# A change to a kernel

A Trainium2 kernel in raw Bass. Each change is traced through the code before it is run; then its result is given, and at the end why.

## The inputs

From the reference program:

~~~python
D_MODEL = 1024
BATCH = 1
SEQ = 256
DEPTH = 2
N_A = DEPTH // 2
N_B = DEPTH - N_A
D_FF = 2816
D_RNN = 1280
N_GATE_BLOCKS = 5
GATE_BW = D_RNN // N_GATE_BLOCKS
CONV_WIDTH = 4
LRU_C = 8.0
N_HEADS = 16
HEAD_DIM = D_MODEL // N_HEADS
DILATION_PAIRS = ((128, 1), (512, 4), (2048, 16))
N_GROUPS = len(DILATION_PAIRS)
DEEPNORM_ALPHA = float((2 * DEPTH) ** 0.25)
DEEPNORM_BETA = float((8 * DEPTH) ** -0.25)
LN_EPS = 1e-5
NEG_INF = -1e30
N_META = 16
CHUNK = 128
PAD = (-N_META) % CHUNK
RET_HEADS = 4
RET_DK = 48
RET_DV = 96
RET_QK = RET_HEADS * RET_DK
RET_W = RET_HEADS * RET_DV
POOL_WINDOWS = (2, 4, 8, 16)
POOL_GROUP = 64
POOL_W = len(POOL_WINDOWS) * POOL_GROUP
FOX_HEADS = 6
FOX_DH = 64
FOX_W = FOX_HEADS * FOX_DH
D_MIX = RET_W + POOL_W + FOX_W
IN_SPLITS = (RET_QK, RET_QK, RET_W, RET_W, POOL_W, FOX_W, FOX_W, FOX_W, FOX_HEADS)
D_IN = sum(IN_SPLITS)
D_FF_2 = -(-8 * D_MODEL // (3 * 256)) * 256
ROPE_BASE = 10000.0
NEG_INF_2 = -1e30
def setup_inputs(seed=0):
    out = dict(first_inputs(seed))
    for name, value in second_inputs(seed + 1).items():
        if name != "x":
            out[name + "_2"] = value
    return out
def setup_inputs(seed=0):
    import zlib
    import numpy as np
    out = dict(_drawn_inputs(seed))
    spreads = {}
    factors = {'rg_conv_b': 5.294,
     'rg_gate_b': 8.0,
     'ln_emb_g_2': 5.212,
     'ln_emb_b_2': 5.05,
     'ret_gn_g_2': 8.0,
     'ln1_g_2': 3.87,
     'ln1_b_2': 3.765,
     'ln2_g_2': 4.111,
     'ln2_b_2': 3.903}
    for name, (base, spread) in spreads.items():
        noise = np.random.default_rng([zlib.crc32(name.encode()), seed]).standard_normal(out[name].shape)
        drawn = base * np.exp(spread * noise) if base else spread * noise
        out[name] = __import__('jax').numpy.asarray(drawn.astype(out[name].dtype))
    for name, factor in factors.items():
        out[name] = (out[name] * factor).astype(out[name].dtype)
    return out
~~~

## The kernel

This version passes the check below. Parts that the changes do not touch are left out, as marked.

~~~python
import numpy as np
import concourse.bass as bass
from concourse import mybir
P = 128
D = 1024
KD = D // P
SEQ = 256
META = 16
TOK = SEQ + META
FF = 2816
KF = FF // P
HALF_F = KF // 2
RNN = 1280
KR = RNN // P
GATE_BLOCKS = 5
RG_ORDER = ([("u", m) for m in range(3)] + [x for b in range(3) for x in (("u", 2 * b + 3), ("u", 2 * b + 4), ("gate", b))]
            + [("u", 9), ("gate", 3), ("y", 0), ("gate", 4)] + [("y", m) for m in range(1, KR)])
U_BEHIND = {("u", 2): (0,), ("u", 3): (1,), ("u", 4): (2,), ("u", 5): (3,), ("u", 6): (4, 5), ("u", 7): (6,), ("u", 8): (7,),
            ("u", 9): (8,), ("gate", 3): (9,)}
RG_VECTOR = [("y", m) for m in range(1, 6)]
H_PARTS = ((0, 5), (5, 8), (8, 10))
CONV = 4
HEADS = 16
GROUPS = 3
PAIRS = HEADS // 2
HD = 64
DILATIONS = ((128, 1), (512, 4), (2048, 16))
SCORES = P + SEQ
RET_HEADS, RET_DK, RET_DV = 4, 48, 96
HALF_DK = RET_DK // 2
POOL_WINDOWS = (2, 4, 8, 16)
POOL_PAD = max(POOL_WINDOWS)
FOX_HEADS, FOX_W = 6, 384
LOGIT_ROW = RET_DV
LOGIT_ROWS = 2 * FOX_HEADS
LAYERS_2 = 2
ALPHA = float(4.0 ** 0.25)
LN_EPS = 1e-5
SLOTS = 4
FIRST = 2
AHEAD = 2
CHUNK = HALF_F * P
QT = (112, 96, 64)
QT_AT = (0, 112, 208)
KEY_COLS = tuple(TOK - a for a in QT_AT)
KEY_AT = (0, TOK, TOK + KEY_COLS[1])
KEYS_ALL = sum(KEY_COLS)
FOX_COLS = tuple(a + n for a, n in zip(QT_AT, QT))
FOX_AT = (0, FOX_COLS[0], FOX_COLS[0] + FOX_COLS[1])
FOX_SCORES = sum(FOX_COLS)
MIX_K = RET_HEADS + 2 + 3
WIN_TILES = 22
ROT0, VR0, GATE0, POOL0, FOX0 = 0, 4, 7, 11, 13
N_LN = 11
C_G, C_B = 0, N_LN * KD
C_CW = 2 * N_LN * KD
C_CB = C_CW + CONV * KR
C_GB = C_CB + KR
C_LAM = C_GB + 2 * KR
C_GN = C_LAM + KR
C_PS = C_GN + LAYERS_2 * RET_HEADS
C_BF = C_PS + LAYERS_2 * 2
N_PAR = C_BF + LAYERS_2
B_EXP = 0
B_SEL = B_EXP + RET_HEADS * P
B_ONE = B_SEL + FOX_HEADS * P
B_COS = B_ONE + TOK
B_SIN = B_COS + TOK
B_DEC = B_SIN + TOK
B_MASK = B_DEC + RET_HEADS * KEYS_ALL
B_CNT = B_MASK + FOX_SCORES
B_HEAD = B_CNT + 2 * TOK
B_LO = B_HEAD + RET_HEADS * RET_HEADS
N_B = B_LO + 1
class Stage:
    def __init__(self, name, chunks, tiles, units):
        self.name, self.chunks, self.tiles, self.units = name, chunks, tiles, units
        self.cols = tiles * P
        self.n0 = self.u0 = 0
# ... lines 80 to 96 left out
def build(nc, x_in, meta_in, par_in, con_in, bias_in, con2_in, poolw_in, weights, out):
    fp32, fp32r = mybir.dt.float32, mybir.dt.float32r
    ALU, ACT = mybir.AluOpType, mybir.ActivationFunctionType
    AX = mybir.AxisListType
# ... lines 101 to 104 left out
    slab = nc.sbuf_tensor("slab", [P, slab_bytes // 4], fp32)
    slab.__enter__()
    cursor = [first]
    def place(name, free, dtype=fp32):
        t = nc.alloc_sbuf_tensor_at(name, [P, *free], dtype, offset=cursor[0])
        cursor[0] += -(-4 * int(np.prod(free)) // 32) * 32
        assert cursor[0] <= first + slab_bytes, name
        return t
    raw = [place(f"raw{i}", [CHUNK]) for i in range(SLOTS)]
    whi = [place(f"whi{i}", [CHUNK], fp32r) for i in range(SLOTS)]
    wlo = [place(f"wlo{i}", [CHUNK], fp32r) for i in range(SLOTS)]
    x_hi = place("x_hi", [KD, TOK], fp32r)
    x_lo = place("x_lo", [KD, TOK], fp32r)
    ax = place("ax", [KD, TOK])
# ... lines 119 to 122 left out
    hhi_at = cursor[0]
    h_hi = place("h_hi", [KF, TOK], fp32r)
    hlo_at = cursor[0]
    h_lo = place("h_lo", [KF, TOK], fp32r)
# ... lines 127 to 197 left out
    psum = nc.psum_tensor("psum", [P, 8, 512], fp32)
    ps = psum.__enter__()
    sems = []
    def sem(name):
        s = nc.semaphore(name)
        sems.append(s)
        return s.__enter__()
# ... lines 205 to 296 left out
    block = block_guard.__enter__()
    def steps(eng, count, body, start=0, done=0):
        full = (count - AHEAD) // SLOTS
        for s in range(SLOTS * done, SLOTS * start):
            body(s // SLOTS, s % SLOTS)
        if full - start > 1:
            with eng.Fori(start, full) as i:
                for j in range(SLOTS):
                    body(i, j)
        else:
            full = start
        for s in range(SLOTS * full, count):
            body(s // SLOTS, s % SLOTS)
    def at(st, i, j):
        return SLOTS * i + (st.n0 + j), (st.n0 + j) % SLOTS, i + (st.n0 + j) // SLOTS
    def ahead(st, i, j):
        cols = st.cols
        if isinstance(i, int) and SLOTS * i + j + AHEAD >= st.chunks:
            if st.next is None:
                return None
            cols = st.next.cols
        return *at(st, i, j + AHEAD), cols
    def early_split(st, i, j):
        return (st.name == "o" or st.name.startswith("mixo")) and isinstance(i, int) and SLOTS * i + j < 2
# ... lines 321 to 336 left out
    tokens = {st.name: SEQ if st.n0 < by_name["mix0"].n0 or st.n0 > by_name["mix1"].n0 else TOK for st in stages}
    h_at = lambda st: META if st.name == "mixo1" else 0
    token_starts = lambda T: [tok0(T) + min(t * P, T - P) for t in range(-(-T // P))]
    two_banks = lambda s: s % 2
    norm_stages = [x[0] for x in norms if x[0] != "emb"]
    behind_norm = {a.next.name for a in stages if a.name in norm_no and a.next}
    acc = lambda bank, T: ps[:, bank, 0:T]
    h_base = [KF * f for f in range(6)]
    @block.sync
    def _(sp):
        def load(st, i, j, first=False):
            n, slot, _ = at(st, i, j)
            if not first:
                sp.wait_ge(w_lo_done, n - SLOTS + 1)
            sp.dma_start(raw[slot][:, 0:st.cols], weights[st.name][SLOTS * i + j]).then_inc(raw_landed[slot], 16)
        for st in stages:
            start = 0
            if st.n0 == 0:
                for j in range(SLOTS):
                    load(st, 0, j, first=True)
                    if j < 2:
                        half = slice(KD // 2 * j, KD // 2 * (j + 1))
                        sp.dma_start(r[:, half, META:TOK], x_in[:, half, :]).then_inc(x_landed[j], 16)
                    if j == 1:
                        sp.dma_start(par[:, :], par_in).then_inc(par_landed, 16)
                sp.dma_start(con[:, :], con_in).then_inc(inputs_in, 16)
                sp.dma_start(r[:, :, 0:META], meta_in).then_inc(inputs_in, 16)
                start = 1
            if st.name == "in1":
# ... lines 366 to 384 left out
        for k in range(KD):
            sp.wait_ge(y_done, KD + k + 1)
            sp.dma_start(out[:, k, :], r[:, k, META:TOK]).then_inc(out_landed, 16)
        sp.wait_ge(out_landed, 16 * KD)
    @block.tensor
    def _(pe):
        def products(slot, tile, hi, lo, bank, T, start, stop, rows=P):
            w = slice(tile * P, (tile + 1) * P)
            nc.tensor.matmul(acc(bank, T), whi[slot][0:rows, w], hi, start=start, stop=False)
            nc.tensor.matmul(acc(bank, T), whi[slot][0:rows, w], lo, start=False, stop=False)
            return nc.tensor.matmul(acc(bank, T), wlo[slot][0:rows, w], hi, start=False, stop=stop)
        def x_tile(k, T):
            return x_hi[:, k, tok0(T):TOK], x_lo[:, k, tok0(T):TOK]
        def from_x(st, i, j, bank, behind, arriving=False):
            T = tokens[st.name]
            n, slot, _ = at(st, i, j)
            pe.wait_ge(acc_free, behind)
            pe.wait_ge(w_lo_done, n + 1)
            for k in range(KD):
                if arriving:
                    pe.wait_ge(x_ready, k + 1)
                last = products(slot, k, *x_tile(k, T), bank, T, k == 0, k == KD - 1)
            last.then_inc(chunk_used, 1)
        def first_chunks(st):
            T = tokens[st.name]
            pe.wait_ge(w_lo_done, st.n0 + FIRST)
            for k in range(KD):
                pe.wait_ge(x_ready, KD * x_of[st.name] + k + 1)
                for j in range(FIRST):
                    last = products((st.n0 + j) % SLOTS, k, *x_tile(k, T), j, T, k == 0, k == KD - 1)
                    if k == KD - 1:
                        last.then_inc(chunk_used, 1)
        def all_from_x(st, behind):
            pe.wait_ge(acc_free, st.u0)
            if st.n0:
                first_chunks(st)
            else:
                for j in range(FIRST):
                    from_x(st, 0, j, j, st.u0, arriving=True)
            for j in range(FIRST, SLOTS):
                from_x(st, 0, j, j, behind(0, j))
            steps(pe, st.chunks, lambda i, j: from_x(st, i, j, j, behind(i, j)), start=1, done=1)
        def from_h(st, i, j, tiles, ready=None, begun=None):
            first = isinstance(i, int) and i == 0
            todo = [k for k in range(tiles) if not (begun and first and j < 2 and k in begun)]
            if len(todo) == tiles:
                pe.wait_ge(acc_free, SLOTS * i + (st.u0 + j - 3))
                pe.wait_ge(w_lo_done, at(st, i, j)[0] + 1)
            for n, k in enumerate(todo):
                if ready and j == 0 and first:
                    ready(k)
                last = h_products(st, i, j, k, len(todo) == tiles and n == 0, n == len(todo) - 1)
            last.then_inc(chunk_used, 1)
            shift(st, i, j)
        def h_products(st, i, j, k, start, stop):
            T = tokens[st.name]
            t = slice(h_at(st), h_at(st) + T)
            rows = RET_DV if st.name.startswith("mixo") and k < RET_HEADS else P
            return products(at(st, i, j)[1], k, h_hi[0:rows, k, t], h_lo[0:rows, k, t], j, T, start, stop, rows)
        def begin(st, j, k):
            if k == 0:
                pe.wait_ge(acc_free, st.u0)
                pe.wait_ge(w_lo_done, st.n0 + j + 1)
            h_products(st, 0, j, k, k == 0, False)
        def keep_warm(count):
            for _ in range(count):
                nc.tensor.matmul(acc(7, SEQ), h_hi[:, 0, 0:P], h_hi[:, 0, 0:SEQ], start=True, stop=True)
        def shift(st, i, j):
            if isinstance(i, int) and i == 0 and j == (2 if st.chunks == 2 * KD else 1):
                T = tokens[st.name]
                pe.wait_ge(inputs_in, 32)
                pe.wait_ge(acc_free, st.u0 + 1)
                nc.tensor.matmul(acc(7, T), ones_d, r[:, 0, tok0(T):TOK], start=True, stop=True).then_inc(shift_done, 1)
        def ffn(f):
            st = by_name[f"in{f}"]
            all_from_x(st, lambda i, j: 2 * i + (st.u0 + j // 2 - 1))
            so = by_name[f"out{f}"]
            T = tokens[so.name]
            def half(i, j):
                n, slot, _ = at(so, i, j)
                if j % 2 == 0:
                    pe.wait_ge(acc_free, 2 * i + (so.u0 + j // 2 - 1))
                pe.wait_ge(w_lo_done, n + 1)
                for t in range(HALF_F):
                    k = (j % 2) * HALF_F + t
                    if t == 0 or k >= KF - 2:
                        pe.wait_ge(h_ready, h_base[f] + (HALF_F if k == 0 else KF - 2 if t == 0 else k + 1))
                    last = products(slot, t, h_hi[:, k, 0:T], h_lo[:, k, 0:T], j // 2, T, k == 0, k == KF - 1)
                last.then_inc(chunk_used, 1)
                shift(so, i, j)
            steps(pe, so.chunks, half, start=1)
        def layer_norm(name):
            n = norm_no[name]
            T = norms[n][1]
            t = slice(tok0(T), TOK)
            starts = token_starts(T)
            started = []
            def means(tile, first=False, last=False):
                return nc.tensor.matmul(acc(4, T), ones_d, tile[:, t], start=first, stop=last)
            def token_means(tile, col, last=False):
                for m, c in enumerate(starts):
                    ins = nc.tensor.matmul(ps[:, 5, col + m:col + m + 1], tile[:, c:c + P], ones_d[:, 0:1],
                                           start=not started, stop=last and m == len(starts) - 1, skip_group_check=True)
                    started.append(1)
                return ins
            if name == "emb":
                pe.wait_ge(xc_done, 4 * n)
                for k in range(KD):
                    pe.wait_ge(y_done, k + 1)
                    ins = means(r[:, k, :], k == 0, k == KD - 1)
                ins.then_inc(mean_done, 1)
                pe.wait_ge(emb_squares, 1)
                ins = token_means(sums[:, 1, :], 4, True)
            else:
                pe.wait_ge(sums_done, norm_stages.index(name) + 1)
                means(sums[:, 0, :], first=True)
                token_means(sums[:, 0, :], 0)
                token_means(sums[:, 1, :], 4)
                pe.wait_ge(acc_free, by_name[name].u0 + by_name[name].units)
                means(r[:, KD - 1, :], last=True).then_inc(mean_done, 1)
                token_means(r[:, KD - 1, :], 0)
                pe.wait_ge(sq_done, KD * (n + 1))
                ins = token_means(sq[:, KD - 1, :], 4, True)
            ins.then_inc(stat_done, 1)
            keep_warm(6)
            pe.wait_ge(rstd_done, n + 1)
            for m, c in enumerate(starts):
                ins = nc.tensor.matmul(ps[:, 6, c - starts[0]:c - starts[0] + P], rstd_t[:, m:m + 1].broadcast_to([P, P]),
                                       ident, start=True, stop=True)
            ins.then_inc(spread, 1)
            keep_warm(12)
        def recurrent():
            st, so = by_name["rg"], by_name["rg_out"]
            pe.wait_ge(acc_free, st.u0)
            first_chunks(st)
            dense = [s for s, (kind, _) in enumerate(RG_ORDER) if kind != "gate"]
            for s in range(FIRST, st.chunks):
                kind, b = RG_ORDER[s]
                i, j = s // SLOTS, s % SLOTS
                if kind != "gate":
                    c = dense.index(s)
                    from_x(st, i, j, c % 4, st.u0 + (dense[c - 4] + 1 if c >= 4 else 0))
                    continue
                n, slot, _ = at(st, i, j)
                pe.wait_ge(w_lo_done, n + 1)
                if b:
                    pe.wait_ge(acc_free, st.u0 + RG_ORDER.index(("gate", b - 1)) + 1)
                pe.wait_ge(u_ready, 2 * b + 2)
                for m in range(4):
                    for k in range(2):
                        c = KR + 2 * b + k
                        last = products(slot, 2 * m + k, h_hi[:, c, 0:SEQ], h_lo[:, c, 0:SEQ], 4 + m, SEQ, k == 0, k == 1)
                last.then_inc(chunk_used, 1)
            pe.wait_ge(rg_ready, 1)
            early = range(*H_PARTS[0])
            for j in range(2):
                for k in early:
                    begin(so, j, k)
            def ready(k):
                for n, (first, _) in enumerate(H_PARTS):
                    if k == first:
                        pe.wait_ge(rg_ready, n + 1)
            steps(pe, so.chunks, lambda i, j: from_h(so, i, j, KR, ready=ready, begun=early))
        def keys_values():
            st = by_name["kv"]
            all_from_x(st, lambda i, j: SLOTS * i + (st.u0 + j - 3))
            pe.wait_ge(acc_free, st.u0 + st.units)
            for t in range(2):
                for m in range(KD):
                    last = nc.tensor.transpose(ps[:, 4 + 2 * t + m // 4, (m % 4) * P:(m % 4 + 1) * P],
                                               sq[:, m, t * P:(t + 1) * P], ident)
            last.then_inc(vT_done, 1)
        def attention():
            st = by_name["q"]
            pe.wait_ge(acc_free, st.u0)
            pe.wait_ge(v_copied, 4)
            def query(s):
                if s == 0:
                    first_chunks(st)
                if s >= FIRST:
                    from_x(st, s // SLOTS, s % SLOTS, two_banks(s), st.u0 + s - 1)
            def scores(a):
                hp, rows = a // 2, slice(HD * (a % 2), HD * (a % 2 + 1))
                pe.wait_ge(acc_free, st.u0 + GROUPS * (hp + 1))
                if a:
                    pe.wait_ge(biased, a)
                for g in range(GROUPS):
                    nc.tensor.matmul(ps[:, 2 + g, 0:P], qT[rows, hp % 2, g, 0:P], kT[rows, hp, 0:P], start=True, stop=True)
                    last = nc.tensor.matmul(ps[:, 2 + g, P:SCORES], qT[rows, hp % 2, g, P:SEQ], kT[rows, hp, :],
                                            start=True, stop=True)
                last.then_inc(scored, 1)
            def transposed(a):
                pe.wait_ge(probs_ready, a + 1)
                if a:
                    pe.wait_ge(pT_copied, a)
                for n in range(SCORES // P):
                    last = nc.tensor.transpose(ps[:, 5, n * P:(n + 1) * P], s_at[:, a % 2, 0, n * P:(n + 1) * P], ident)
                last.then_inc(pT_done, 1)
            def values(a):
                hp, e = a // 2, a % 2
                o = ps[HD * e:HD * (e + 1), 6 + hp % 2, :]
                pe.wait_ge(pT_copied, a + 1)
                if hp >= 2:
                    pe.wait_ge(at_ready, hp - 1)
                col = slice(HD * a, HD * (a + 1))
                nc.tensor.matmul(o[:, 0:SEQ], v_tok[:, 0, col], pT[:, a % 2, 0:SEQ], start=True, stop=False)
                nc.tensor.matmul(o[:, P:SEQ], v_tok[:, 1, col], pT[:, a % 2, SEQ:SEQ + P],
                                 start=False, stop=True).then_inc(pv_done, 1)
            so, early = by_name["o"], range(PAIRS - 2)
            for hp in range(PAIRS + 2):
# ... lines 595 to 624 left out
        def hybrid(l):
# ... lines 626 to 629 left out
            def tile(s):
                if s == 0:
                    first_chunks(st)
                if s >= FIRST:
                    from_x(st, s // SLOTS, s % SLOTS, two_banks(s), st.u0 + s - 1)
            def token_tiles(t):
                return slice(QT_AT[t], QT_AT[t] + QT[t])
            score_bank = lambda h: 2 if h % 2 == 0 else 6
            def fox_scores(h):
# ... lines 639 to 649 left out
                for q, (bank, c) in enumerate(((b, 0), (b, FOX_AT[1]), (b + 1, 0))):
                    n = FOX_COLS[q]
                    o = ps[0:QT[q], bank, c:c + n]
                    nc.tensor.matmul(o, qf[rows, h // 2, token_tiles(q)], kf[rows, h // 2, 0:n], start=True, stop=False)
                    parts = slice(LOGIT_ROW, LOGIT_ROW + LOGIT_ROWS)
                    last = nc.tensor.matmul(o, sel_r[parts, h * P:h * P + QT[q]], c_parts[parts, 0:n], start=False, stop=True)
                last.then_inc(scored, 1)
            def fox_transposed(h):
                pe.wait_ge(probs_ready, HEADS + f0 + h + 1)
                pe.wait_ge(pT_copied, HEADS + f0 + h)
                b = h % 3
                for k in range(3):
                    for q in range(k, 3):
                        to, c = KEY_AT[k] + QT_AT[q] - QT_AT[k], FOX_AT[q] + QT_AT[k]
                        last = nc.tensor.transpose(ps[0:QT[k], 4, to:to + QT[q]], s_fox[0:QT[q], b, c:c + QT[k]],
                                                   con[0:QT[q], 0:QT[q]])
                last.then_inc(pT_done, 1)
            def by_values(o, v, col, weights_t):
                for k in range(3):
                    last = nc.tensor.matmul(o[:, QT_AT[k]:TOK], v[0:QT[k], k, col],
                                            weights_t[0:QT[k], KEY_AT[k]:KEY_AT[k] + KEY_COLS[k]], start=k == 0, stop=k == 2)
                return last
            def fox_values(h):
                o = ps[HD * (h % 2):HD * (h % 2 + 1), 5, :]
                pe.wait_ge(pT_copied, HEADS + f0 + h + 1)
                pe.wait_ge(at_ready, PAIRS + 3 * l + h // 2)
                by_values(o, vf_tok, slice(HD * h, HD * (h + 1)), pT_fox[:, h % 2, :]).then_inc(pv_done, 1)
            def transposes(src, tiles, dst_bank):
                for t in range(3):
                    for m in range(tiles):
                        last = nc.tensor.transpose(ps[0:QT[t], dst_bank[t][0], dst_bank[t][1] + m * P:dst_bank[t][1] + (m + 1) * P],
                                                   src[:, m, token_tiles(t)], ident)
                return last
            vT_bank = (5, 6, 7)
            out_bank = (4, 5, 6, 7)
            def ret_scores(h):
# ... lines 686 to 691 left out
                for k in range(3):
                    o = ps[0:QT[k], 2 + h % 2, KEY_AT[k]:KEY_AT[k] + KEY_COLS[k]]
                    for half in range(2):
                        last = nc.tensor.matmul(o, rot[rows, 2 + half, token_tiles(k)], rot[rows, half, QT_AT[k]:TOK],
                                                start=half == 0, stop=half == 1)
                last.then_inc(ret_s, 1)
            def ret_values(h):
                n = RET_HEADS * l + h
                pe.wait_ge(ret_d, n + 1)
                if h == 0:
                    pe.wait_ge(vt2_copied, 2 * l + 1)
                o = ps[0:RET_DV, out_bank[h], :]
                by_values(o, vr_tok, slice(RET_DV * h, RET_DV * (h + 1)), s_fox[:, h % 2, 0:KEYS_ALL]).then_inc(ret_o, 1)
            def ret_means(h):
                pe.wait_ge(ret_osb, RET_HEADS * l + h + 1)
                nc.tensor.matmul(ps[0:RET_DV, out_bank[h], 0:TOK], ones_head[0:RET_DV, 0:RET_DV], osb[0:RET_DV, h, :],
                                 start=True, stop=True).then_inc(ret_mean, 1)
            def ret_variance(h):
                pe.wait_ge(ret_sq, RET_HEADS * l + h + 1)
                heads = con2[0:RET_DV, B_HEAD + RET_HEADS * h:B_HEAD + RET_HEADS * (h + 1)]
                nc.tensor.matmul(ps[0:RET_HEADS, 2, 0:TOK], heads, sqh[0:RET_DV, h % 2, :],
                                 start=h == 0, stop=h == RET_HEADS - 1).then_inc(ret_var, 1)
            def ret_spread(h):
                pe.wait_ge(ret_rstd, l + 1)
                nc.tensor.matmul(ps[0:RET_DV, out_bank[h], 0:TOK], con2[0:RET_HEADS, B_EXP + h * P:B_EXP + h * P + RET_DV],
                                 std4[0:RET_HEADS, :], start=True, stop=True).then_inc(ret_bc, 1)
            def pool_products():
                pe.wait_ge(pool_done, l + 1)
                pe.wait_ge(ret_std, l + 1)
                for m in range(2):
                    last = nc.tensor.matmul(acc(2 + m, TOK), poolw[:, l, m, :], w_b[:, m, POOL_PAD:], start=True, stop=True)
                last.then_inc(pool_mm, 1)
            for s in range(WIN_TILES):
# ... lines 725 to 745 left out
            def begin_output(tiles):
                for j, k in tiles:
                    begin(so, j, k)
# ... lines 749 to 773 left out
        for _ in range(8):
            nc.tensor.matmul(acc(7, SEQ), sums[:, 0, 0:P], sums[:, 0, 0:SEQ], start=True, stop=True)
        ffn(0)
        layer_norm("out0")
# ... lines 778 to 795 left out
    def _(act):
        own = [0]
        def link(ins):
            own[0] += 1
            ins.then_inc(act_step, 1)
            act.wait_ge(act_step, own[0])
        def round_chunk(n, slot, rnd, cols, count=1):
            act.wait_ge(raw_landed[slot], 16 * rnd + 16)
            if not isinstance(n, int) or n >= SLOTS:
                act.wait_ge(chunk_used, n - SLOTS + 1)
            nc.scalar.activation(whi[slot][:, 0:cols], raw[slot][:, 0:cols], ACT.Copy).then_inc(w_hi_done, count)
        def next_chunk(st, i, j, count=1):
            a = ahead(st, i, j)
            if a:
                round_chunk(*a, count)
        def round_ahead(st, i, j, count=1):
            if early_split(st, i, j):
                return
            if st.name in behind_norm and isinstance(i, int) and i == 0:
                if j < 2:
                    next_chunk(st, i, j + 2)
                n, t = last_norm
                for k in range((0, 0, 2, 5)[j], (0, 2, 5, KD)[j]):
                    nc.scalar.activation(ax[:, k, t], r[:, k, t], ACT.Identity, scale=ALPHA,
                                         bias=ab[:, KD * n + k:KD * n + k + 1]).then_inc(ax_done, 1)
            else:
                next_chunk(st, i, j, count)
        last_norm = []
        def before_norm(st):
            nc.scalar.activation(spare[:, :], eps[:, :], ACT.Sqrt)
            if st.next:
                round_chunk(*ahead(st.next, 0, 0))
        def start():
            round_chunk(0, 0, 0, stages[0].cols)
            for k in range(KD):
                act.wait_ge(x_landed[k // (KD // 2)], 16)
                nc.scalar.activation(x_hi[:, k, META:TOK], r[:, k, META:TOK], ACT.Copy).then_inc(x_hi_done, 1)
                if k == 1:
                    round_chunk(1, 1, 0, stages[0].cols)
            act.wait_ge(par_landed, 16)
            nc.scalar.activation(ab[:, :], par[:, C_B:C_B + N_LN * KD], ACT.Copy, scale=ALPHA)
            link(nc.scalar.activation(lser[:, 0, :], par[:, C_LAM:C_LAM + KR], ACT.Abs))
            nc.scalar.activation(lser[:, 1, :], lser[:, 0, :], ACT.Exp, scale=-1.0).then_inc(ser_e, 1)
        def first_ax(half):
            for k in range(KD // 2 * half, KD // 2 * (half + 1)):
                nc.scalar.activation(ax[:, k, META:TOK], r[:, k, META:TOK], ACT.Copy, scale=ALPHA).then_inc(ax_done, 1)
        def ffn(f):
            st = by_name[f"in{f}"]
            T = tokens[st.name]
            def step(i, j):
                round_ahead(st, i, j)
                if f == 0 and isinstance(i, int) and i and j % 2:
                    first_ax(j // 2)
                if j % 2 == 0:
                    p = 2 * i + j // 2
                    act.wait_ge(chunk_used, SLOTS * i + (st.n0 + j + 1))
                    act.wait_ge(acc_free, 2 * i + (st.u0 + j // 2 - 1))
                    nc.scalar.activation(sgate[:, j // 2, 0:T], acc(j, T), ACT.Silu).then_inc(gate_done, 1)
            steps(act, st.chunks, step, start=1)
            so = by_name[f"out{f}"]
            def out_step(i, j):
                round_ahead(so, i, j)
                if j % 2:
                    if isinstance(i, int) and SLOTS * i + j == so.chunks - 1:
                        before_norm(so)
                    square(so, 2 * i, j // 2)
            steps(act, so.chunks, out_step, start=1)
        def square(st, i, j):
            T = tokens[st.name]
            t = slice(tok0(T), TOK)
            if isinstance(i, int) and i + j == 0:
                return
            if isinstance(i, int) and i + j == 1:
                act.wait_ge(shifted, norm_stages.index(st.name) + 1)
                nc.scalar.activation(sq[:, 0, t], r[:, 0, t], ACT.Square).then_inc(sq_done, 1)
            act.wait_ge(acc_free, i + (st.u0 + j + 1))
            nc.scalar.activation(sq[:, i + j, t], r[:, i + j, t], ACT.Square).then_inc(sq_done, 1)
        def squares(st):
            def step(i, j):
                m = SLOTS * i + j
                round_ahead(st, i, j)
                if m == st.chunks - 1:
                    before_norm(st)
                if m:
                    square(st, 0, m - 1)
            steps(act, st.chunks, step)
            square(st, 0, st.chunks - 1)
        def layer_norm(name):
# ... lines 884 to 903 left out
            for k in range(KD):
                act.wait_ge(xn_done, KD * n + k + 1)
                if kind == "x":
                    nc.scalar.activation(x_hi[:, k, t], r[:, k, t], ACT.Identity, bias=b(k)).then_inc(x_hi_done, 1)
                else:
                    nc.scalar.activation(r[:, k, t], r[:, k, t], ACT.Identity, bias=b(k)).then_inc(y_done, 1)
            last_norm[:] = n, t
        def recurrent():
            st = by_name["rg"]
            col = lambda c, k: par[:, c + k:c + k + 1]
            def round_u(m):
                act.wait_ge(conv_done, m + 1)
                nc.scalar.activation(h_hi[:, KR + m, 0:SEQ], uc[:, m, :], ACT.Copy).then_inc(u_hi_done, 1)
            def tanh(m):
                nc.scalar.activation(tnh[:, m, :], dec[:, m, :], ACT.Tanh, scale=spc[:, m:m + 1]).then_inc(tanh_done, 1)
            def decay(m):
                act.wait_ge(tanh_done, m + 1)
                nc.scalar.activation(dec[:, m, :], dec[:, m, :], ACT.Exp, scale=nspc[:, m:m + 1]).then_inc(dec_done, 1)
            def decay_squared(half):
                act.wait_ge(dec_done, 5 * half + 5)
                if half:
                    act.wait_ge(v_arg, 1)
                nc.scalar.activation(a2[:, :, :], dec[:, 5 * half:5 * half + 5, :], ACT.Square).then_inc(a2_done, 1)
            def root(half):
                c = slice(5 * half, 5 * half + 5)
                act.wait_ge(v_arg, half + 1)
                nc.scalar.activation(tnh[:, c, :], tnh[:, c, :], ACT.Sqrt).then_inc(v_root, 1)
            def gelu(part):
                first, end = H_PARTS[part]
                act.wait_ge(acc_free, st.u0 + RG_ORDER.index(("y", end - 1)) + 1)
                nc.scalar.activation(ybr[:, first:end, :], ybr[:, first:end, :], ACT.Gelu_apprx_tanh).then_inc(gelu_done, 1)
            def round_result(part):
                first, end = H_PARTS[part]
                act.wait_ge(rg_prod, part + 1)
                nc.scalar.activation(h_hi[:, first:end, 0:SEQ], dec[:, first:end, :], ACT.Copy).then_inc(rg_hi, 1)
            act.wait_ge(pad_zero, 1)
            for s, (kind, m) in enumerate(RG_ORDER):
# ... lines 941 to 964 left out
                if kind == "u":
                    bank = acc((m % 4), SEQ)
                    if m >= 2:
                        act.wait_ge(conv_done, m - 1)
# ... lines 969 to 971 left out
                elif kind == "gate":
                    for d in range(2):
                        nc.scalar.activation(dec[:, 2 * m + d, :], acc(4 + d, SEQ), ACT.Sigmoid, bias=col(C_GB, 2 * m + d))
                    for d in range(2):
                        last = nc.scalar.activation(ybr[:, 2 * m + d, :], acc(6 + d, SEQ), ACT.Sigmoid,
                                                    bias=col(C_GB, KR + 2 * m + d))
                    last.then_inc(acc_free, 1)
                else:
                    act.wait_ge(iu_done, m // 2 + 1)
                    nc.scalar.activation(ybr[:, m, :], acc((KR + m) % 4, SEQ), ACT.Copy).then_inc(acc_free, 1)
            gelu(2)
            round_result(1)
            round_result(2)
            squares(by_name["rg_out"])
        def keys_values():
            st = by_name["kv"]
            for s in range(2 * KD):
                round_ahead(st, s // SLOTS, s % SLOTS)
                act.wait_ge(chunk_used, st.n0 + s + 1)
                dst = kT[:, s, :] if s < KD else sq[:, s - KD, 0:SEQ]
                nc.scalar.activation(dst, acc(s % SLOTS, SEQ), ACT.Copy).then_inc(acc_free, 1)
            act.wait_ge(vT_done, 1)
            for t in range(2):
                for half in range(2):
                    nc.scalar.activation(v_tok[:, t, 512 * half:512 * half + 512], ps[:, 4 + 2 * t + half, :],
                                         ACT.Copy).then_inc(v_copied, 1)
        def attention():
            st = by_name["q"]
            def query(s):
                round_ahead(st, s // SLOTS, s % SLOTS)
                act.wait_ge(chunk_used, st.n0 + s + 1)
                hp = s // GROUPS
                if hp >= 2:
                    act.wait_ge(scored, 2 * hp - 2)
                nc.scalar.activation(qT[:, hp % 2, s % GROUPS, :], acc(two_banks(s), SEQ), ACT.Copy,
                                     scale=float(HD) ** -0.5).then_inc(acc_free, 1)
            def exps(a):
                act.wait_ge(nmax_done, a + 1)
                b = a % 2
                nc.scalar.activation(s_at[:, b, :, 0:P], s_at[:, b, :, 0:P], ACT.Exp,
                                     bias=nmax[:, b, 0:1], accum_out=den[:, b, 0:1])
                nc.scalar.activation(s_at[:, b, :, P:], s_at[:, b, :, P:], ACT.Exp,
                                     bias=nmax[:, b, 1:2], accum_out=den[:, b, 1:2]).then_inc(probs, 1)
            def copy_transposed(a):
                act.wait_ge(pT_done, a + 1)
                if a >= 2:
                    act.wait_ge(pv_done, a - 1)
                nc.scalar.activation(pT[:, a % 2, :], ps[:, 5, 0:SCORES], ACT.Copy).then_inc(pT_copied, 1)
            def round_output(hp):
                act.wait_ge(pv_done, 2 * hp + 2)
                nc.scalar.activation(h_hi[:, hp, 0:SEQ], acc(6 + hp % 2, SEQ), ACT.Copy).then_inc(at_hi, 1)
            for hp in range(PAIRS + 2):
                a, b, behind = 2 * hp - 2, 2 * hp - 1, 2 * hp - 3
# ... lines 1025 to 1045 left out
        def hybrid(l):
# ... lines 1047 to 1049 left out
            def tile(s):
                src = acc(two_banks(s), TOK)
                act.wait_ge(chunk_used, st.n0 + s + 1)
                if s < VR0:
# ... lines 1054 to 1074 left out
            def exps(h):
                act.wait_ge(nmax_done, HEADS + f0 + h + 1)
                b = h % 2
                for q, (c, n, m) in enumerate(zip(FOX_AT, FOX_COLS, QT)):
                    last = nc.scalar.activation(s_fox[0:m, h % 3, c:c + n], s_fox[0:m, h % 3, c:c + n], ACT.Exp,
                                                bias=nmax_f[0:m, b, q:q + 1], accum_out=den_f[0:m, b, q:q + 1])
                last.then_inc(probs, 1)
            def copy_transposed(h):
                act.wait_ge(pT_done, HEADS + f0 + h + 1)
                if h >= 2:
                    act.wait_ge(pv_done, HEADS + f0 + h - 1)
                for k in range(3):
                    c = slice(KEY_AT[k], KEY_AT[k] + KEY_COLS[k])
                    last = nc.scalar.activation(pT_fox[0:QT[k], h % 2, c], ps[0:QT[k], 4, c], ACT.Copy)
                last.then_inc(pT_copied, 1)
            def round_output(hp):
                act.wait_ge(pv_done, HEADS + f0 + 2 * hp + 2)
                nc.scalar.activation(h_hi[:, RET_HEADS + 2 + hp, :], acc(5, TOK), ACT.Copy).then_inc(at_hi, 1)
            def copy_values(n, dst, banks):
                cols = FOX_W
                act.wait_ge(vt2_done, 2 * l + n + 1)
                for t in range(3):
                    last = nc.scalar.activation(dst[0:QT[t], t, 0:cols], ps[0:QT[t], banks[t], 0:cols], ACT.Copy)
                last.then_inc(vt2_copied, 1)
            out_bank = (4, 5, 6, 7)
            hd = slice(0, RET_DV)
            for s in range(WIN_TILES):
# ... lines 1102 to 1126 left out
                if n == 12:
                    act.wait_ge(pool_mm, l + 1)
                    for m in range(2):
                        nc.scalar.activation(h_hi[:, RET_HEADS + m, :], acc(2 + m, TOK), ACT.Copy,
                                             scale=par[:, C_PS + 2 * l + m:C_PS + 2 * l + m + 1]).then_inc(pool_hi, 1)
                tile(s)
# ... lines 1133 to 1166 left out
    def _(dve):
        own = [0]
        def link(ins):
            own[0] += 1
            ins.then_inc(dve_step, 1)
            dve.wait_ge(dve_step, own[0])
        V = nc.vector
        f = lambda ap: ap.bitcast(fp32)
        def rest_of_chunk(n, slot, rnd, cols):
            dve.wait_ge(w_hi_done, n + 1)
            V.tensor_tensor(wlo[slot][:, 0:cols], raw[slot][:, 0:cols], f(whi[slot][:, 0:cols]),
                            ALU.subtract).then_inc(w_lo_done, 1)
        def rest_ahead(st, i, j):
            if early_split(st, i, j):
                return
            if st.name in behind_norm and isinstance(i, int) and i == 0:
                if j >= 2:
                    return
                j += 2
            a = ahead(st, i, j)
            if a:
                rest_of_chunk(*a)
        def log1p(part, e, s, s2, p):
            if part == 0:
                link(V.tensor_scalar(s, e, 2.0, None, ALU.add))
                link(V.reciprocal(s, s))
            elif part == 1:
                link(V.tensor_tensor(s, s, e, ALU.mult))
                link(V.tensor_tensor(s2, s, s, ALU.mult))
                link(V.tensor_scalar(p, s2, 1.0 / 17, None, ALU.mult))
            else:
                for odd in ((15, 13), (11, 9), (7, 5), (3,))[part - 2]:
                    link(V.scalar_tensor_tensor(p, p, 1.0 / odd, s2, ALU.add, ALU.mult))
        def start():
            V.memset(sums[:, :, :], 0.0).then_inc(zeros, 1)
            link(V.memset(eps[:, :], LN_EPS))
            dve.sem_inc(acc_free, SLOTS)
            rest_of_chunk(0, 0, 0, stages[0].cols)
            for k in range(KD):
                dve.wait_ge(x_hi_done, k + 1)
                V.tensor_tensor(x_lo[:, k, META:TOK], r[:, k, META:TOK], f(x_hi[:, k, META:TOK]),
                                ALU.subtract).then_inc(x_ready, 1)
                if k == 1:
                    rest_of_chunk(1, 1, 0, stages[0].cols)
        def parameters(part):
            s, s2, p = lser[:, 2, :], lser[:, 3, :], lser[:, 4, :]
            dve.wait_ge(ser_e, 1)
            for n in ((0,), (1, 2), (3, 4), (5,))[part]:
                log1p(n, lser[:, 1, :], s, s2, p)
            if part == 3:
                link(V.scalar_tensor_tensor(s, p, 1.0, s, ALU.add, ALU.mult))
                link(V.tensor_scalar(s2, par[:, C_LAM:C_LAM + KR], -1.0, 0.0, ALU.mult, ALU.max))
                link(V.scalar_tensor_tensor(s, s, 2.0, s2, ALU.mult, ALU.add))
                link(V.tensor_scalar(nspc[:, :], s, -8.0, None, ALU.mult))
                V.tensor_scalar(spc[:, :], s, 8.0, None, ALU.mult).then_inc(spc_done, 1)
        def ffn(fn):
            st = by_name[f"in{fn}"]
            T = tokens[st.name]
            h0 = h_base[fn]
            def step(i, j):
# ... lines 1227 to 1229 left out
                if j % 2:
# ... lines 1231 to 1233 left out
                    dve.wait_ge(gate_done, 2 * i + (KF * fn + b + 1))
                    V.tensor_tensor(prod[:, b, 0:T], sgate[:, b, 0:T], acc(j, T), ALU.mult).then_inc(acc_free, 1)
                    dve.wait_ge(acc_free, 2 * i + (st.u0 + b + 1))
                    V.tensor_copy(h_hi[:, p, 0:T], prod[:, b, 0:T]).then_inc(h_hi_done, 1)
                    dve.wait_ge(h_hi_done, 2 * i + (h0 + b + 1))
                    V.tensor_tensor(h_lo[:, p, 0:T], prod[:, b, 0:T], f(h_hi[:, p, 0:T]),
# ... lines 1240 to 1243 left out
            def out_step(i, j):
                rest_ahead(so, i, j)
                if j % 2:
                    add_tile(so, 2 * i, j // 2, j // 2, SLOTS * i + (so.n0 + j + 1), 0.5 if fn < 4 else 1.0)
            steps(dve, so.chunks, out_step, start=1)
        def new_sums(st):
            dve.wait_ge(ax_done, KD * (x_of[st.name] + 1))
            link(V.memset(sums[:, :, :], 0.0))
        def add_tile(st, i, j, bank, chunks_used, scale):
            T = tokens[st.name]
# ... lines 1254 to 1257 left out
            def less_shift(tile, signal):
                return V.scalar_tensor_tensor(tile, acc(7, T), float(-KD), tile, ALU.mult, ALU.add).then_inc(signal, 1)
            def add_square(late):
                dve.wait_ge(sq_done, i + (KD * norm_no[st.name] + j - late + 1))
                return V.tensor_tensor(sums[:, 1, t], sums[:, 1, t], sq[:, i + (j - late), t], ALU.add)
# ... lines 1263 to 1277 left out
            dve.wait_ge(chunk_used, chunks_used)
            V.scalar_tensor_tensor(r[:, m, t], acc(bank, T), scale, ax[:, m, t], ALU.mult, ALU.add).then_inc(acc_free, 1)
            if not first and not last:
                dve.wait_ge(acc_free, i + (st.u0 + j + 1))
                V.tensor_tensor(sums[:, 0, t], sums[:, 0, t], r[:, m, t], ALU.add)
        def add_to_ax(st):
            new_sums(st)
            def step(i, j):
                rest_ahead(st, i, j)
                add_tile(st, SLOTS * i, j, j, SLOTS * i + (st.n0 + j + 1), 1.0)
            steps(dve, st.chunks, step)
        def layer_norm(name):
# ... lines 1290 to 1293 left out
            def centre(k):
                mean = acc(4, T).unsqueeze(1).broadcast_to([P, 2, T])
                V.tensor_tensor(r[:, k:k + 2, t], r[:, k:k + 2, t], mean, ALU.subtract).then_inc(xc_done, 1)
# ... lines 1297 to 1317 left out
            for k in range(KD + 1):
# ... lines 1319 to 1322 left out
                if k < KD:
                    V.scalar_tensor_tensor(r[:, k, t], r[:, k, t], par[:, C_G + KD * n + k:C_G + KD * n + k + 1],
                                           acc(6, T), ALU.mult, ALU.mult).then_inc(xn_done, 1)
                if k and kind == "x":
                    c = C_B + KD * n + k - 1
# ... lines 1328 to 1334 left out
        def recurrent():
            st = by_name["rg"]
            V.memset(upad[:, :, 0:CONV - 1], 0.0).then_inc(pad_zero, 1)
            def rest_of_u(m):
                dve.wait_ge(u_hi_done, m + 1)
                V.tensor_tensor(h_lo[:, KR + m, 0:SEQ], uc[:, m, :], f(h_hi[:, KR + m, 0:SEQ]), ALU.subtract).then_inc(u_ready, 1)
            def convolve(m):
                dve.wait_ge(u_raw, m + 1)
                dve.wait_ge(acc_free, st.u0 + RG_ORDER.index(("u", m)) + 1)
                for j in range(CONV - 1):
                    ins = V.scalar_tensor_tensor(uc[:, m, :], upad[:, m % 2, j:j + SEQ],
                                                 par[:, C_CW + j * KR + m:C_CW + j * KR + m + 1], uc[:, m, :], ALU.mult, ALU.add)
                    if j < CONV - 2:
                        link(ins)
                ins.then_inc(conv_done, 1)
            def gate_input(b):
                dve.wait_ge(acc_free, st.u0 + RG_ORDER.index(("gate", b)) + 1)
                c = slice(2 * b, 2 * b + 2)
                V.tensor_tensor(uc[:, c, :], uc[:, c, :], ybr[:, c, :], ALU.mult).then_inc(iu_done, 1)
            def root_argument(half):
                c = slice(5 * half, 5 * half + 5)
                dve.wait_ge(a2_done, half + 1)
                V.scalar_tensor_tensor(tnh[:, c, :], a2[:, :, :], 1.0, tnh[:, c, :], ALU.add, ALU.mult).then_inc(v_arg, 1)
            def scan(half):
                c = slice(5 * half, 5 * half + 5)
                dve.wait_ge(v_root, half + 1)
                link(V.tensor_tensor(uc[:, c, :], uc[:, c, :], tnh[:, c, :], ALU.mult))
                for m in range(5 * half, 5 * half + 5):
                    V.tensor_tensor_scan(tnh[:, m, :], dec[:, m, :], uc[:, m, :], 0.0, ALU.mult, ALU.add).then_inc(dve_step, 1)
                    own[0] += 1
            def product(part):
                c = slice(*H_PARTS[part])
                dve.wait_ge(dve_step, own[0])
                dve.wait_ge(gelu_done, part + 1)
                V.tensor_tensor(dec[:, c, :], tnh[:, c, :], ybr[:, c, :], ALU.mult).then_inc(rg_prod, 1)
            def rest_of_result(part):
                first, end = H_PARTS[part]
                dve.wait_ge(rg_hi, part + 1)
                V.tensor_tensor(h_lo[:, first:end, 0:SEQ], dec[:, first:end, :], f(h_hi[:, first:end, 0:SEQ]),
                                ALU.subtract).then_inc(rg_ready, 1)
# ... lines 1375 to 1406 left out
        def keys_values():
            st = by_name["kv"]
            steps(dve, st.chunks, lambda i, j: rest_ahead(st, i, j), start=1)
        def attention():
            st = by_name["q"]
            def rest(s):
                rest_ahead(st, s // SLOTS, s % SLOTS)
            def bias_max(a):
                slope = float(2.0 ** (-8.0 * (a + 1) / HEADS))
                b = a % 2
                dve.wait_ge(scored, a + 1)
                if a >= 2:
                    dve.wait_ge(pT_done, a - 1)
                V.scalar_tensor_tensor(s_at[:, b, :, :], dist[:, :, :], slope, ps[:, 2:2 + GROUPS, 0:SCORES],
                                       ALU.mult, ALU.add).then_inc(biased, 1)
                dve.wait_ge(biased, a + 1)
                V.tensor_reduce(nmax[:, b, 0:1], s_at[:, b, :, 0:P], AX.XY, ALU.max, negate=True)
                V.tensor_reduce(nmax[:, b, 1:2], s_at[:, b, :, P:], AX.XY, ALU.max, negate=True).then_inc(nmax_done, 1)
            def sum_groups(a):
                b = a % 2
                dve.wait_ge(probs, a + 1)
                V.reciprocal(rden[:, b, :], den[:, b, :])
                s = s_at[:, b, 0, :]
                link(V.tensor_tensor(s, s, s_at[:, b, 1, :], ALU.add))
                link(V.tensor_tensor(s, s, s_at[:, b, 2, :], ALU.add))
                V.tensor_scalar(s_at[:, b, 0, 0:P], s_at[:, b, 0, 0:P], rden[:, b, 0:1], None, ALU.mult)
                V.tensor_scalar(s_at[:, b, 0, P:], s_at[:, b, 0, P:], rden[:, b, 1:2], None, ALU.mult).then_inc(probs_ready, 1)
            def rest_of_output(hp):
                dve.wait_ge(at_hi, hp + 1)
                V.tensor_tensor(h_lo[:, hp, 0:SEQ], acc(6 + hp % 2, SEQ), f(h_hi[:, hp, 0:SEQ]), ALU.subtract).then_inc(at_ready, 1)
            dve.wait_ge(bias_landed, 16)
            for hp in range(PAIRS + 2):
# ... lines 1439 to 1457 left out
        def hybrid(l):
# ... lines 1459 to 1462 left out
            def rest(s):
                rest_ahead(st, s // SLOTS, s % SLOTS)
# ... lines 1465 to 1496 left out
            def normalise(h):
                b = h % 2
                dve.wait_ge(probs, HEADS + f0 + h + 1)
                for q in range(3):
                    ins = V.reciprocal(rden_f[0:QT[q], b, q:q + 1], den_f[0:QT[q], b, q:q + 1])
                link(ins)
                for q, (c, n, m) in enumerate(zip(FOX_AT, FOX_COLS, QT)):
                    s = s_fox[0:m, h % 3, c:c + n]
                    ins = V.tensor_scalar(s, s, rden_f[0:m, b, q:q + 1], None, ALU.mult)
                ins.then_inc(probs_ready, 1)
            def rest_of_output(hp):
                dve.wait_ge(at_hi, PAIRS + 3 * l + hp + 1)
                k = RET_HEADS + 2 + hp
                V.tensor_tensor(h_lo[:, k, :], acc(5, TOK), f(h_hi[:, k, :]), ALU.subtract).then_inc(at_ready, 1)
            def rotate(which):
                x1, x2 = rot_in[:, 2 * which, :], rot_in[:, 2 * which + 1, :]
                cos, sin = k2(B_COS, TOK), k2(B_SIN, TOK)
                dve.wait_ge(acc_free, st.u0 + ROT0 + 2 * which + 2)
                for half, (p, q, op) in enumerate(((cos, sin, ALU.subtract), (sin, cos, ALU.add))):
                    V.tensor_tensor(rtmp[:, 0, :], x1, p, ALU.mult)
                    link(V.tensor_tensor(rtmp[:, 1, :], x2, q, ALU.mult))
                    ins = V.tensor_tensor(rot[:, 2 * which + half, :], rtmp[:, 0, :], rtmp[:, 1, :], op)
                    ins.then_inc(rot_done, 1)
                    dve.wait_ge(rot_done, 4 * l + 2 * which + half + 1)
# ... lines 1521 to 1539 left out
            def decay(h):
                n = RET_HEADS * l + h
                dve.wait_ge(ret_s, n + 1)
                if h >= 2:
                    dve.wait_ge(ret_o, n - 1)
                c = B_DEC + h * KEYS_ALL
                for k in range(3):
                    at = slice(KEY_AT[k], KEY_AT[k] + KEY_COLS[k])
                    ins = V.tensor_tensor(s_fox[0:QT[k], h % 2, at], ps[0:QT[k], 2 + h % 2, at],
                                          k2(c, KEYS_ALL)[0:QT[k], at], ALU.mult)
                ins.then_inc(ret_d, 1)
            out_bank = (4, 5, 6, 7)
            hd = slice(0, RET_DV)
            def centre(h):
                dve.wait_ge(ret_mean, RET_HEADS * l + h + 1)
                V.tensor_tensor(osb[hd, h, :], osb[hd, h, :], ps[hd, out_bank[h], 0:TOK], ALU.subtract).then_inc(ret_xc, 1)
            def gated(h):
                n = RET_HEADS * l + h
                dve.wait_ge(ret_bc, n + 1)
                dve.wait_ge(silu2, l + 1)
                c = C_GN + n
                link(V.scalar_tensor_tensor(osb[hd, h, :], osb[hd, h, :], par[hd, c:c + 1], ps[hd, out_bank[h], 0:TOK], ALU.mult, ALU.mult))
                link(V.tensor_tensor(osb[hd, h, :], osb[hd, h, :], gsb[hd, h, :], ALU.mult))
                V.tensor_copy(h_hi[hd, h, :], osb[hd, h, :]).then_inc(ret_hi, 1)
                dve.wait_ge(ret_hi, n + 1)
                V.tensor_tensor(h_lo[hd, h, :], osb[hd, h, :], f(h_hi[hd, h, :]), ALU.subtract).then_inc(ret_ready, 1)
            for s in range(WIN_TILES):
                rest(s)
# ... lines 1568 to 1671 left out
def chunks(w, halves=1):
    K, M = w.shape
    w = w.reshape(halves, K // halves // P, P, M // P, P).transpose(3, 0, 2, 1, 4)
    return np.ascontiguousarray(w.reshape(M // P * halves, P, K // halves))
def paired(gate, up):
    K = gate.shape[0]
    return np.stack([gate.reshape(K, KF, P), up.reshape(K, KF, P)], 2).reshape(K, 2 * FF)
def hybrid_columns(w):
    parts = np.split(w, np.cumsum([192, 192, 384, 384, 256, 384, 384, 384]), axis=1)
    q, k, v, g, u, qf, kf, vf, logits = parts
    def halves(a):
        a = a.reshape(D, RET_HEADS, 2, HALF_DK)
        t = np.zeros((D, 2, RET_HEADS, 32), w.dtype)
        t[..., :HALF_DK] = a.transpose(0, 2, 1, 3)
        return t.reshape(D, 2 * P)
    def padded(a):
        t = np.zeros((D, RET_HEADS, P), w.dtype)
        t[..., :RET_DV] = a.reshape(D, RET_HEADS, RET_DV)
        return t
    g = padded(g)
    g[:, 0, LOGIT_ROW:LOGIT_ROW + LOGIT_ROWS] = np.tile(logits, 2)
    return np.concatenate([halves(q), halves(k), v, g.reshape(D, RET_HEADS * P), u, qf, kf, vf], axis=1)
def hybrid_rows(w):
    t = np.zeros((RET_HEADS, P, D), w.dtype)
    t[:, :RET_DV] = w[:RET_HEADS * RET_DV].reshape(RET_HEADS, RET_DV, D)
    return np.concatenate([t.reshape(-1, D), w[RET_HEADS * RET_DV:]], axis=0)
def tiles(v):
    return v.reshape(-1, P).T
def kernel(**inputs):
# ... lines 1701 to 1738 left out
    par[LOGIT_ROW:LOGIT_ROW + LOGIT_ROWS, C_BF:] = np.tile(a["b_f_2"].T, (2, 1))
# ... lines 1740 to 1750 left out
    d = {n: nc.dram_tensor(n, v.shape, mybir.dt.float32, kind="ExternalInput").ap() for n, v in arrays.items()}
    out = nc.dram_tensor("out", (P, KD, SEQ), mybir.dt.float32, kind="ExternalOutput").ap()
# ... lines 1753 to 1757 left out
~~~

## The check

Each version is built for the chip and then run in the instruction-level simulator with its race detector on. The run must end, and the outputs must be finite and agree with the reference within bounds. A version can fail by a data race, a semaphore race, a deadlock, NaN or inf, wrong values, a read of memory that it has not written, or a refusal by the build. The simulator fills memory that was never written with NaN and refuses most reads of bytes that still belong to an earlier tile. The race detector takes semaphore waits and drains, with what follows from them, as order. Queue order serves between TensorE's matmuls and transposes, except in the row-tile case below; on another engine it does not order a compute instruction's write after an earlier compute instruction's read, whatever the distance. It also counts as data races, when nothing orders them, two engines on one PSUM bank and 32-partition quadrant, reads included; two matmuls from different row tiles of one tiling mode into one bank and quadrant; and two Pool instructions in which different Q7 cores both read or both write the same 16 partitions, the cores being counted from each operand's start partition. A wait on an engine's compute instruction covers its earlier compute instructions. Most reads of SBUF or PSUM bytes last written under another tensor's name are refused, padding included.

## Change 1, to the kernel above

~~~diff
--- before.py
+++ after.py
@@ -446,9 +446,9 @@
                 pe.wait_ge(acc_free, st.u0)
                 pe.wait_ge(w_lo_done, st.n0 + j + 1)
             h_products(st, 0, j, k, k == 0, False)
-        def keep_warm(count):
+        def keep_warm(count, of=h_hi[:, 0, 0:SEQ]):
             for _ in range(count):
-                nc.tensor.matmul(acc(7, SEQ), h_hi[:, 0, 0:P], h_hi[:, 0, 0:SEQ], start=True, stop=True)
+                nc.tensor.matmul(acc(7, SEQ), of[:, 0:P], of, start=True, stop=True)
         def shift(st, i, j):
             if isinstance(i, int) and i == 0 and j == (2 if st.chunks == 2 * KD else 1):
                 T = tokens[st.name]
@@ -535,6 +535,7 @@
                         c = KR + 2 * b + k
                         last = products(slot, 2 * m + k, h_hi[:, c, 0:SEQ], h_lo[:, c, 0:SEQ], 4 + m, SEQ, k == 0, k == 1)
                 last.then_inc(chunk_used, 1)
+            keep_warm(24, x_hi[:, 0, META:TOK])
             pe.wait_ge(rg_ready, 1)
             early = range(*H_PARTS[0])
             for j in range(2):
~~~

### Trace

1. Hunk by hunk.
 - Hunk 1: `keep_warm(count, of=h_hi[:, 0, 0:SEQ])` gets an operand argument. The matmul becomes `acc(7, SEQ)` from `of[:, 0:P]` and `of`. It touches PSUM bank 7, h_hi by default, and no semaphore.
 - Hunk 2: in PE `recurrent`, `keep_warm(24, x_hi[:, 0, META:TOK])` comes after the RG_ORDER loop and before `pe.wait_ge(rg_ready, 1)`. It touches bank 7 and x_hi tile 0, columns 16 to 271.

2. Does the default change the old callers? `layer_norm` calls `keep_warm(6)` and `keep_warm(12)`. There `of` is [128, 256], `of[:, 0:P]` is columns 0 to 127 of tile 0, and the moving operand is columns 0 to 255. These are the bytes of the removed line. An access pattern is sliced again elsewhere (`o[:, 0:SEQ]` with `o = ps[...]`), and h_hi is placed before the definition runs. The old calls are unchanged.

3. Are the new operands legal? x_hi is `place("x_hi", [KD, TOK], fp32r)`. META:TOK is 272 − 16 = 256 columns. The stationary operand is 128 × 128 and the moving one 128 × 256, both fp32r in SBUF. The output is 256 fp32, 1 KiB inside one 2 KiB bank, over 128 partitions. Start and stop are both true, so each matmul is its own group. This is legal.

4. Who wrote x_hi[:, 0, 16:272]? Stage rg precedes mix0, so its tokens are SEQ and `x_tile` reads `tok0(T):TOK`. `first_chunks(st)` waits `x_ready, KD * x_of[st.name] + k + 1` before using x_hi tile 0, and the new read comes later on PE. Every y chunk also reads the same tile through `from_x`, the last being y 9. The bytes are written, under that name, and finite. Part of the placement is left out, so an overlay on x_hi cannot be seen; the printed saved addresses are `hhi_at` and `hlo_at`.

5. Who writes x_hi next, and can that overtake the 24 reads? The wait that releases y 9's chunk does not cover them, because `chunk_used` increments before them. The next printed writer is ACT's `layer_norm` for rg_out, behind `act.wait_ge(xn_done, ...)`. The DVE instruction that increments xn_done reads `acc(6, T)`, the result of the PE spread matmuls. Those stand after the 24 on PE, and a wait on a PE instruction covers earlier ones. The DVE wait itself is in a left-out part of layer_norm, but the dependence on bank 6 is printed. The read-then-write hazard closes there.

6. Is bank 7 still being read when the first warming matmul starts? The gate products write banks `4 + m`, so m = 3 is bank 7. ACT reads it through `acc(6 + d, SEQ)` with d = 1, then `last.then_inc(acc_free, 1)`. No wait follows gate 4 by name, so the y waits must carry it.
 - RG_ORDER indices: u 0 to 2 are 0 to 2; the three triples take 3 to 11; u 9 is 12, gate 3 is 13, y 0 is 14, gate 4 is 15, and y 1 to y 9 are 16 to 24.
 - First y trips: y 0 is dense index 10 and waits for dense[6] + 1. Early trips need not cover gate 4.
 - Last trip: y 9 is dense index 19. dense[15] is y 5 at index 20, so PE waits `acc_free >= u0 + 21`.

7. Can 21 be reached without gate 4? RG_VECTOR names y 1 to y 5 (the lines that use it are left out); ACT's else branch copies every y tile and increments acc_free. ACT before gate 4 gives 10 u, 4 gates and y 0: 15. With no other increments the count is 15, six short. ACT's y 1 to y 8 follow gate 4 in ACT's loop. So 21 implies gate 4's increment, on its last sigmoid; that covers the other three too. A middle check: y 8 (dense 18) waits for 20, which could not be met without gate 4 either, and y 9's wait still stands before the warming. The bank 7 reader is finished.

8. Are there other bank 7 users while the 24 run? The y tiles use banks 0 to 3 (`c % 4`, and `acc((KR + m) % 4, SEQ)`). The previous `less_shift` reads of bank 7 precede gate 0, which overwrites the bank already. Scans, gelu and products are in SBUF only. The next value wanted from bank 7 is the rg_out `shift`, a PE matmul with start=True behind the 24 in queue order, followed by shift_done. Full-array matmuls share one row tile, so queue order serves between them.

9. Does the choice of x_hi matter beside h_hi? ACT's `round_result(0)` may be writing h_hi[:, 0:5] at this time, ahead of `rg_ready`. The new call does not read h_hi. The `early` begins still wait for rg_ready.

10. Can it hang or disturb a count? There is no new wait or increment. chunk_used was raised before the warming, so DVE and ACT reach rg_ready regardless. `begin(so, 0, 0)` keeps its waits.

11. Weighing: no fault found. The riskiest access is the first write to bank 7 against gate 4's sigmoid read, closed by y 9's `pe.wait_ge(acc_free, behind)` at u0 + 21, six above what is reachable without gate 4. The remaining doubt lies in left-out RG lines. The forecast is a pass.

Verdict before the run: it passes the check (chance of passing: 91 in 100).

### Result

The version passed the check.

## Why change 1 passed

A near version read memory that it had not written, or went out of bounds:

~~~text
RuntimeError: Attempt to read data for sbuf tensor h_hi_66 (id: 24) accessed memory that's partially uninitialized
~~~

From that version to this one:

~~~diff
--- before.py
+++ after.py
@@ -447,7 +447,7 @@
                 pe.wait_ge(w_lo_done, st.n0 + j + 1)
             h_products(st, 0, j, k, k == 0, False)
-        def keep_warm(count, of=h_hi):
+        def keep_warm(count, of=h_hi[:, 0, 0:SEQ]):
             for _ in range(count):
-                nc.tensor.matmul(acc(7, SEQ), of[:, 0, META:META + P], of[:, 0, META:TOK], start=True, stop=True)
+                nc.tensor.matmul(acc(7, SEQ), of[:, 0:P], of, start=True, stop=True)
         def shift(st, i, j):
             if isinstance(i, int) and i == 0 and j == (2 if st.chunks == 2 * KD else 1):
@@ -536,5 +536,5 @@
                         last = products(slot, 2 * m + k, h_hi[:, c, 0:SEQ], h_lo[:, c, 0:SEQ], 4 + m, SEQ, k == 0, k == 1)
                 last.then_inc(chunk_used, 1)
-            keep_warm(24, x_hi)
+            keep_warm(24, x_hi[:, 0, META:TOK])
             pe.wait_ge(rg_ready, 1)
             early = range(*H_PARTS[0])
~~~

The easiest place to break was the column range of the shared helper. Printed feed-forward code writes `h_hi[:, p, 0:T]`, and `in0` stands before mix0, so T is SEQ: columns 0 to 255 of the 272.

The near version made every default call read `of[:, 0, META:TOK]`, columns 16 to 271, of `h_hi`. Columns 256 to 271 are then not written after `ffn(0)`, and the message says "partially uninitialized" for `h_hi_66`. It names no reader; likely it is `keep_warm(6)` in `layer_norm("out0")`.

In this version the default `of=h_hi[:, 0, 0:SEQ]`, with `of[:, 0:P]`, gives the old callers their old bytes. The new caller brings its own range, `x_hi[:, 0, META:TOK]`, which `start()` writes and PE has already read in `first_chunks`.

The rule on unwritten bytes comes from the check and the message.

Bank 7 is the other risk: gate 4's sigmoid reads it. The y 9 wait for `st.u0 + 21` cannot be met without gate 4's increment, since ACT's earlier ones make only 15.

On a chip. No chip run of this version is shown, and a pass in the simulator leaves that open.

The trace in hindsight. The forecast was right. Steps 2 and 4 decide the read range: the old callers keep columns 0 to 127 and 0 to 255, and x_hi columns 16 to 271 are already written. Steps 6 and 7 close bank 7; recounted, y 5 stands at index 20, so y 9 waits for 21, and 10 + 4 + 1 = 15. Step 5 rested partly on the left-out wait before bank 6 is read. The pass supports it, and settles the doubt in step 4 about an overlay on x_hi for the simulator only.

To carry over. When a warming helper gets an operand argument, check for every caller that the exact columns read are written by then; two buffers whose tiles are both TOK columns wide (x_hi has KD tiles, h_hi has KF) here hold their valid columns at different offsets.
